# A change to a kernel

A Trainium2 kernel in Tile. Each change is traced through the code before it is run; then its result is given, and at the end why.

## The inputs

From the reference program:

~~~python
D_MODEL = 1024
BATCH = 1
SEQ = 1024
DEPTH = 1
N_META = 16
EPS = 1e-6
N_BRANCH = 4
POOL_WINDOWS = (2, 4, 8, 16)
POOL_GROUP = 64
POOL_W = POOL_GROUP * 4
MLA_HEADS = 8
QK_NOPE = 64
QK_ROPE = 32
V_DIM = 64
Q_RANK = 256
KV_RANK = 128
ROPE_THETA = 10000.0
MLA_W = MLA_HEADS * V_DIM
Q_BLOCK = 128
CONF_W = 256
CONF_K = 31
SC_W = 256
SC_K = 3
IN_SPLITS = (POOL_W, POOL_W,
             Q_RANK, KV_RANK, QK_ROPE, MLA_W,
             2 * CONF_W, CONF_W,
             3 * SC_W, SC_W,
             N_BRANCH * D_MODEL)
IN_W = sum(IN_SPLITS)
N_MEM = 256
D_MIX = D_MODEL
ML_HEADS = 4
ML_DH = D_MIX // 2 // ML_HEADS
ML_W = ML_HEADS * ML_DH
ML_CHUNK = 64
CONV_W = 4
FX_HEADS = 8
FX_DH = (D_MIX - ML_W) // FX_HEADS
FX_W = FX_HEADS * FX_DH
X_HEADS = 4
X_DH = D_MODEL // X_HEADS
D_FF = 4 * D_MODEL
IN_SIZES = (2 * ML_W, ML_W, ML_W, ML_HEADS, ML_HEADS, FX_W, FX_W, FX_W, FX_HEADS)
IN_COLS = 4 * ML_W + 2 * ML_HEADS + 3 * FX_W + FX_HEADS
def setup_inputs(seed=0):
    out = dict(first_inputs(seed))
    for name, value in second_inputs(seed + 1).items():
        if name != "x":
            out[name + "_2"] = value
    return out
def setup_inputs(seed=0):
    import zlib
    import numpy as np
    out = dict(_drawn_inputs(seed))
    spreads = {}
    factors = {'gate_bias': 8.0,
     'q_norm_g': 8.0,
     'kv_norm_g': 8.0,
     'conf_dw_b': 4.3,
     'conf_ln_g': 2.965,
     'conf_ln_b': 7.571,
     'ml_conv_b_2': 8.0,
     'ml_b_i_2': 64.0,
     'ml_b_f_2': 42.072,
     'fx_b_f_2': 34.928,
     'ln_x_2': 6.886,
     'ln_mem_2': 4.911}
    for name, (base, spread) in spreads.items():
        noise = np.random.default_rng([zlib.crc32(name.encode()), seed]).standard_normal(out[name].shape)
        drawn = base * np.exp(spread * noise) if base else spread * noise
        out[name] = __import__('jax').numpy.asarray(drawn.astype(out[name].dtype))
    for name, factor in factors.items():
        out[name] = (out[name] * factor).astype(out[name].dtype)
    return out
~~~

## The kernel

This version passes the check below. Parts that the changes do not touch are left out, as marked.

~~~python
import math
from contextlib import ExitStack
import numpy as np
import concourse.bass as bass
import concourse.tile as tile
from concourse import mybir
from concourse.masks import make_identity
F32 = mybir.dt.float32
F32R = mybir.dt.float32r
BF16 = mybir.dt.bfloat16
AF = mybir.ActivationFunctionType
ALU = mybir.AluOpType
AX = mybir.AxisListType
PSUM = bass.MemoryType.PSUM
DRAM = bass.MemoryType.DRAM
D = 1024
S = 1024
META = 16
L = S + META
EPS = 1e-6
NEG = -1.0e30
SLOTS = {"B": (1056, 38), "S2": (512, 14), "S1": (256, 10), "st": (16, 24), "P": (512, 8)}
PV, PG, CQ, CKV, KR, MG, CA, CGATE, CG, SB, SC, SX, SG, GL = (
    0, 256, 512, 768, 896, 928, 1440, 1696, 1952, 2208, 2464, 2720, 2976, 3232)
MQ, MK, MV, MO, MI, MF, FQ, FK, FV, FF = 0, 512, 1024, 1536, 2048, 2052, 2056, 2568, 3080, 3592
def pieces(n):
    k = -(-n // 512)
    base = (n // k) // 2 * 2
    out, o = [], 0
    for i in range(k):
        w = base if i < k - 1 else n - o
        out.append((o, w))
        o += w
    assert max(w for _, w in out) <= 512
    return out
def weave(main, fill):
    n = 0
    for i, m in enumerate(main):
        m()
        while n * len(main) < (i + 1) * len(fill):
            fill[n]()
            n += 1
    for f in fill[n:]:
        f()
def interleave(a, b):
    s = [((i + 0.5) / len(x), x[i]) for x in (a, b) for i in range(len(x))]
    return [f for _, f in sorted(s, key=lambda t: t[0])]
# ... lines 48 to 50 left out
    def __init__(self, eng, mem):
        self.eng, self.mem = eng, mem
    def __getattr__(self, f):
        fn = getattr(self.eng, f)
        def call(*args, **kw):
            ins = fn(*args, **kw)
            self.mem.touched(ins, args, kw)
            return ins
        return call
class Mem:
    def __init__(self, tc, sb, pp, last):
        self.tc, self.sb, self.pp = tc, sb, pp
        self.last = last
        self.now = 0
        self.owner = {}
        self.use = []
        self.slot_of = []
        self.log = []
        self.free = {c: list(range(n)) for c, (_, n) in SLOTS.items()}
        self.dies = {}
        self.first = {}
        self.pending = {}
        self.ring = 0
        if last is not None:
            for b, t in enumerate(last):
                self.dies.setdefault(t, []).append(b)
    def new(self, cls, dt, nm):
# ... lines 78 to 96 left out
        t = pool.tile([128, w], dt, tag=f"{cls}{s}", bufs=1, name=f"{nm}_{b}")
        self.owner[t.tensor.name] = b
        return t
    def touched(self, ins, args, kw):
# ... lines 101 to 107 left out
        for b in bufs:
# ... lines 109 to 112 left out
            if b in self.pending:
                self.tc.add_manual_dep(i, self.pending.pop(b), mybir.DependencyInfo(
# ... lines 115 to 122 left out
class X:
    def __init__(self, ker, nk, meta=False):
        self.ker, self.nk, self.t = ker, nk, {}
        self.n = (512 + (META if meta else 0), 512)
        self.off = (META if meta else 0, 0)
    def bufs(self, c, b):
        if (c, b) not in self.t:
            self.t[c, b] = tuple(self.ker.R(2 * self.n[c], nm) for nm in ("xh", "xl"))
        return self.t[c, b]
    def get(self, c, k):
        n = self.n[c]
        return tuple(t[:, (k % 2) * n:(k % 2) * n + n] for t in self.bufs(c, k // 2))
    def main(self, c, k):
        return tuple(t[:, self.off[c]:] for t in self.get(c, k))
    def tok(self, t, k):
        return tuple(v[:, 128 * (t % 4):128 * (t % 4) + 128] for v in self.main(t // 4, k))
class Panel:
    def __init__(self, ker, w, c0, x, evac, fin=None):
        self.ker, self.src, self.x, self.evac, self.fin = ker, (w, c0), x, evac, fin
        self.w, self.left = None, 2
    def step(self, c):
        k = self.ker
        if self.w is None:
            self.w = k.wT(*self.src)
        ps = k.ps()
        k.gemm_T(ps, self.w, self.x, c)
        self.evac(slice(512 * c, 512 * c + 512), ps)
        self.left -= 1
        if not self.left and self.fin is not None:
            self.fin()
    def steps(self):
        return [lambda: self.step(0), lambda: self.step(1)]
class Attend:
    def __init__(self, ker, c, scores, v, nm, bias, y, fin=None):
        self.ker, self.c, self.scores, self.v, self.nm, self.bias, self.y, self.fin = (
            ker, c, scores, v, nm, bias, y, fin)
        self.P = []
    def after(self, prev):
        s = [lambda: self.softmax(0), lambda: self.softmax(1)]
        if prev is not None:
            s += prev.rest()
        return s
    def rest(self):
        return [self.transposes, self.values]
    def softmax(self, j):
        k = self.ker
        act, dve, pool = k.act, k.dve, k.pool
        u = 2 * self.c + j
# ... lines 171 to 177 left out
        for i, (o, w) in enumerate(pc):
# ... lines 179 to 181 left out
            if self.bias is not None:
                m = p[:, o:o + w]
            elif i == len(pc) - 1:
                m = k.mask[:, 512 - w:]
            if m is not None:
# ... lines 187 to 190 left out
            pss.append(ps)
        dve.tensor_reduce(out=rs[:, 0:1], in_=mx[:, :len(pc)], axis=AX.X, op=ALU.max, negate=True)
        for i, (o, w) in enumerate(pc):
            act.activation(out=p[:, o:o + w], in_=pss[i], func=AF.Exp, bias=rs[:, 0:1], accum_out=sm[:, i:i + 1])
        if len(pc) > 1:
            dve.tensor_reduce(out=rs[:, 1:2], in_=sm[:, :len(pc)], axis=AX.X, op=ALU.add)
            dve.reciprocal(rs[:, 2:3], rs[:, 1:2])
        else:
# ... lines 199 to 201 left out
    def transposes(self):
        k, c, nm, P = self.ker, self.c, self.nm, self.P
        if nm:
            ps = k.ps()
            for j in range(2):
                k.tr(ps[:nm, j * 128:(j + 1) * 128], P[j][:, :nm])
            self.pm = (k.S1(dt=F32R)[:nm], k.S1(dt=F32R)[:nm])
            k.split_ps(self.pm[0], self.pm[1], ps[:nm, :256])
        self.PT = []
        for b in range(c + 1):
            th, tl = k.S2(dt=F32R), k.S2(dt=F32R)
            ps = k.ps()
            o = 0
            for kk in (2 * b, 2 * b + 1):
                for j in range(2):
                    if kk > 2 * c + j:
                        continue
                    k.tr(ps[:, o:o + 128], P[j][:, nm + kk * 128:nm + kk * 128 + 128])
                    o += 128
            k.split_ps(th[:, :o], tl[:, :o], ps[:, :o])
            self.PT.append((th[:, :256], tl[:, :256], 0))
            self.PT.append((th[:, 256:o], tl[:, 256:o], 512 - o))
        self.P = None
    def values(self):
        k, c, PT, V = self.ker, self.c, self.PT, self.v()
        ps = k.ps()
        h0, l0, _ = PT[0]
        k.mm(ps[:, :256], V[0], h0, True, False)
        if self.nm:
            k.mm(ps[:, :256], V[8], self.pm[0], False, False)
            k.mm(ps[:, :256], V[8], self.pm[1], False, False)
        for kk in range(1, 2 * c + 2):
            h, l, z = PT[kk]
            k.mm(ps[:, z:256], V[kk], h, False, False)
            k.mm(ps[:, z:256], V[kk], l, False, False)
        k.mm(ps[:, :256], V[0], l0, False, True)
        y = self.y()[:, 256 * c:256 * c + 256]
        t = k.S2()
        k.act.activation(out=t[:64, :256], in_=ps[64:128, :256], func=AF.Copy)
        k.act.activation(out=t[:64, 256:], in_=ps[:64, :256], func=AF.Copy)
        k.pool.tensor_tensor(out=y, in0=t[:64, :256], in1=t[:64, 256:], op=ALU.add)
        if self.fin is not None:
            self.fin()
class OutProj:
    def __init__(self, ker, x, w, resid, save, g, dst, post_g=None):
        self.ker, self.x, self.w, self.resid, self.save, self.g, self.dst = ker, x, w, resid, save, g, dst
        self.post_g, self.o, self.wt, self.done = post_g, {}, {}, set()
    def load(self, half):
        self.wt[half] = self.ker.tok_half(self.w, half)
    def tile(self, t, half):
        if (t, half) in self.done:
            return
        self.done.add((t, half))
        k = self.ker
        if half not in self.wt:
            self.load(half)
        ps = k.tok_tile(self.x, self.wt[half], t)
        if t not in self.o:
            self.o[t] = k.B(nm="o")
        k.act.activation(out=self.o[t][:, 512 * half:512 * half + 512], in_=ps, func=AF.Copy)
    def sums(self, c):
        k, o = self.ker, self.o
        for t in range(4 * c, 4 * c + 4):
            r = k.B(nm="res")
            k.sp.dma_start(r, self.resid[t])
            if self.post_g is not None:
                ss = k.st(1)
                k.sumsq(o[t], ss)
                rs = k.rstd(ss, D)
                k.dve.scalar_tensor_tensor(out=o[t], in0=o[t], scalar=rs, in1=self.gb, op0=ALU.mult, op1=ALU.mult)
            k.dve.tensor_tensor(out=o[t], in0=o[t], in1=r, op=ALU.add)
        return k.norm4([o[t] for t in range(4 * c, 4 * c + 4)], self.save, c)
    def run(self, fill):
        k = self.ker
        if self.post_g is not None:
            self.gb = k.B(nm="gb")
            k.sp.dma_start(self.gb, self.post_g.partition_broadcast(128))
        for t in range(8):
            self.tile(t, 0)
        for t in range(4):
            self.tile(t, 1)
        hn = self.sums(0)
        for t in range(4, 8):
            self.tile(t, 1)
        for f in k.to_T(hn, self.dst, 0, self.g):
            f()
        hn = self.sums(1)
        fill()
        for f in k.to_T(hn, self.dst, 1, self.g):
            f()
class Ker:
    def __init__(self, ctx, tc, a, out, last):
        self.tc, self.nc, self.a, self.out = tc, tc.nc, a, out
        nc = tc.nc
        self.sb = ctx.enter_context(tc.tile_pool(name="sb", bufs=1))
        pp = ctx.enter_context(tc.tile_pool(name="pp", bufs=1, space=PSUM))
        self.dr = ctx.enter_context(tc.tile_pool(name="dr", bufs=1, space=DRAM))
        self.mem = Mem(tc, self.sb, pp, last)
        self.pe, self.act, self.dve, self.pool, self.sp = (
            Eng(e, self.mem) for e in (nc.tensor, nc.scalar, nc.vector, nc.gpsimd, nc.sync))
        self.small = False
        self.lo = self.dve
        self.n = 0
    def name(self, s):
        self.n += 1
        return f"{s}_{self.n}"
    def B(self, dt=F32, w=1024, nm="b"):
        return self.mem.new("B", dt, nm)[:, :w]
    def R(self, w=1024, nm="r"):
        return self.mem.new("B", F32R, nm)[:, :w]
    def S2(self, w=512, dt=F32):
        return self.mem.new("S2", dt, "s2")[:, :w]
    def S1(self, w=256, dt=F32):
        return self.mem.new("S1", dt, "s1")[:, :w]
    def C(self, w, dt=F32, nm="c"):
        nm = self.name(nm)
        return self.sb.tile([128, w], dt, tag=nm, bufs=1, name=nm)
    def st(self, w=16):
        return self.mem.new("st", F32, "st")[:, :w]
    def ps(self):
        return self.mem.new("P", F32, "ps")
    def ws(self):
        return self.mem.new("B", F32, "ws")[:, :1024]
    def wr(self):
        return self.mem.new("B", F32R, "wr")[:, :1024]
    def split_sb(self, hi, lo, src):
        self.pool.tensor_scalar(out=hi, in0=src, scalar1=0.0, scalar2=1.0, op0=ALU.add, op1=ALU.mult)
        self.lo.tensor_tensor(out=lo, in0=src, in1=hi.bitcast(F32), op=ALU.subtract)
    def split_ps(self, hi, lo, src, scale=None):
        if scale is None:
            self.act.activation(out=hi, in_=src, func=AF.Copy)
            self.dve.tensor_tensor(out=lo, in0=src, in1=hi.bitcast(F32), op=ALU.subtract)
        else:
            self.act.activation(out=hi, in_=src, func=AF.Copy, scale=scale)
            self.dve.scalar_tensor_tensor(out=lo, in0=src, scalar=scale, in1=hi.bitcast(F32),
                                          op0=ALU.mult, op1=ALU.subtract)
    def mm(self, out, lhsT, rhs, start, stop):
        self.pe.matmul(out, lhsT, rhs, start=start, stop=stop)
    def mm3(self, out, ah, al, bh, bl, start, stop):
        self.mm(out, ah, bh, start, False)
        self.mm(out, ah, bl, False, False)
        self.mm(out, al, bh, False, stop)
    def tr(self, out, in_):
        p = in_.partition_size() if hasattr(in_, "partition_size") else in_.shape[0]
        self.pe.transpose(out, in_, self.ident[:p, :p])
    def wT(self, w, c0, nk=8, k0=0, n=128):
        m = 512 // n if self.small else 1024 // n
        out = []
        for a in range(0, nk, m):
            b = min(nk - a, m)
            s, h, l = (t[:, :b * n] for t in ((self.ws(), self.wr(), self.wr()) if b * n > 512 else
                                              (self.S2(), self.S2(dt=F32R), self.S2(dt=F32R))))
            self.sp.dma_start(s.rearrange("p (k c) -> p k c", k=b),
                              w[(k0 + a) * 128:(k0 + a + b) * 128, c0:c0 + n].rearrange("(k p) c -> p k c", p=128))
            self.split_sb(h, l, s)
            out += [(h[:, k * n:k * n + n], l[:, k * n:k * n + n]) for k in range(b)]
        return out
    def gemm_T(self, ps, w, x, c, o=0, n=512):
        for k, (wh, wl) in enumerate(w):
            xh, xl = x.get(c, k)
            self.mm3(ps[:, :n], wh, wl, xh[:, o:o + n], xl[:, o:o + n], k == 0, k == len(w) - 1)
    def rstd(self, ss, n, w=1):
        p = ss.shape[0]
        r = self.st(w)[:p]
        self.pool.tensor_scalar(out=r, in0=ss, scalar1=1.0 / n, scalar2=EPS, op0=ALU.mult, op1=ALU.add)
        r2 = self.st(w)[:p]
        self.pool.tensor_tensor(out=r2, in0=r, in1=self.mhalf[:p, :w], op=ALU.pow)
        return r2
    def sumsq(self, src, acc):
        j = self.junk[:src.shape[0], :src.shape[1]]
        self.act.activation(out=j, in_=src, func=AF.Square, accum_out=acc)
    def normalize(self, x):
        ss = self.st(1)
        self.sumsq(x, ss)
        r = self.rstd(ss, D)
        self.dve.tensor_scalar(out=x, in0=x, scalar1=r, scalar2=None, op0=ALU.mult)
    def to_T(self, hn, dst, c, g):
        def step(k):
            ps = self.ps()
            for j in range(4):
                self.tr(ps[:, j * 128:(j + 1) * 128], hn[j][:, k * 128:(k + 1) * 128])
            h, l = dst.main(c, k)
            self.split_ps(h, l, ps, g[:, k:k + 1])
        return [lambda k=k: step(k) for k in range(8)]
    def to_X(self, x):
        d = X(self, len(x))
        for c in range(2):
            for k, t in enumerate(x):
                h, l = d.get(c, k)
                self.split_sb(h, l, t[:, 512 * c:512 * c + 512])
        return d
# ... lines 393 to 428 left out
        ps = self.ps()
# ... lines 430 to 434 left out
    def block1(self):
        a, act, dve, pool = self.a, self.act, self.dve, self.pool
        w_in = a["w_in"][0]
        hT = self.hT = X(self, 8, True)
        def load(c):
            hn = []
            for j in range(4):
                i = 4 * c + j
                x = self.B(nm="x")
                self.sp.dma_start(x, a["x"][0, i * 128:(i + 1) * 128])
                hn.append(x)
            return hn
# ... lines 447 to 489 left out
        def latent_T(c):
            for b in range(3):
                ps = self.ps()
                for j in range(4):
                    self.tr(ps[:, j * 128:(j + 1) * 128], ln[4 * c + j][:, b * 128:(b + 1) * 128])
                if b < 2:
                    self.split_ps(*cqT.get(c, b), ps, qg[:, b:b + 1])
                else:
                    o = META + 512 * c
                    self.split_ps(ckvT[0][:, o:o + 512], ckvT[1][:, o:o + 512], ps, kg[:, 0:1])
# ... lines 500 to 558 left out
        def gate(f):
            self.sp.dma_start(mgd[f], self.silu_proj(MG + f * 128))
        weave([lambda i=i: latent(i) for i in range(4)], self.to_T(x1, hT, 1, g))
# ... lines 562 to 575 left out
        for key, t in hT.t.items():
            keep[key] = []
            for v in t:
                d = self.dr.tile(list(v.shape), F32, name=(nm := self.name("hs")), tag=nm)
# ... lines 580 to 583 left out
        def reload(c):
            for b in range(4):
                for v, d in zip(hT.bufs(c, b), keep[c, b]):
                    self.pool.dma_start(v, d)
# ... lines 588 to 617 left out
            def keys(i, o, n):
                wkh, wkl = d["wkv"]
                d["k"] = kT[2 * (p % 2):2 * (p % 2) + 2]
                ps = self.ps()
                self.mm3(ps[:, :n], wkh[:, hs], wkl[:, hs], ckvT[0][:, o:o + n], ckvT[1][:, o:o + n],
                         True, True)
                for e in range(2):
                    self.split_ps(d["k"][e][0][:64, o:o + n], d["k"][e][1][:64, o:o + n], ps[64 * e:64 * e + 64, :n])
# ... lines 626 to 694 left out
                def scores(ps, u, o, w, e=e, d=d):
                    q, k = d["q"][e], d["k"][e]
                    qs = slice(128 * u, 128 * u + 128)
                    self.mm3(ps, q[0][:, qs], q[1][:, qs], k[0][:, o:o + w], k[1][:, o:o + w], True, True)
# ... lines 699 to 718 left out
    def w1(self, c0):
        return self.wT(self.a["w_in"][0], c0)
    def proj(self, c0, full=False, w=None):
        w = w or self.w1(c0)
        if full:
            cut = ((0, 0, 264, 0), (0, 264, 264, 264), (1, 0, 512, 528))
        else:
            cut = ((0, META, 512, 0), (1, 0, 512, 512))
        for c, o, n, dst in cut:
            ps = self.ps()
            self.gemm_T(ps, w, self.hT, c, o, n)
            yield dst, n, ps[:, :n]
    def silu_proj(self, c0, w=None):
        t = self.B(nm="silu")
        for o, n, ps in self.proj(c0, w=w):
            self.act.activation(out=t[:, o:o + n], in_=ps, func=AF.Silu)
        return t
# ... lines 736 to 775 left out
    def finish(self, y, g):
        for f in range(2):
            self.dve.tensor_tensor(out=y[f], in0=y[f], in1=g[f], op=ALU.mult)
        return self.to_X(y)
    def pool_branch(self):
# ... lines 781 to 783 left out
        def values(f, w):
            v = self.B(w=L, nm="pv")
            for o, n, ps in self.proj(PV + 128 * f, True, w):
                act.activation(out=v[:, o:o + n], in_=ps, func=AF.Copy)
            return v
# ... lines 789 to 813 left out
        def mix(f, w, x):
            y = self.B(nm="py")
            for c in range(2):
                ps = self.ps()
                sl = slice(512 * c, 512 * c + 512)
                self.mm3(ps, *w, x[0][:, sl], x[1][:, sl], True, True)
                act.activation(out=y[:, sl], in_=ps, func=AF.Copy, scale=ps_col[:, f:f + 1])
            return y
        v1 = values(1, self.w1(PV + 128))
# ... lines 823 to 831 left out
    def sc_branch(self):
# ... lines 833 to 835 left out
        for f in range(2):
            u = self.B(w=L, nm="scu")
            for o, n, ps in self.proj(SC + 128 * f, True):
                act.activation(out=u[:, o:o + n], in_=ps, func=AF.Copy)
            for o, n, ps in self.proj(SX + 128 * f, True):
                dve.tensor_tensor(out=u[:, o:o + n], in0=ps, in1=u[:, o:o + n], op=ALU.mult)
            yy = self.B(nm="scy")
# ... lines 843 to 852 left out
    def conf_a(self):
        y, z = [], []
        cut = ((0, 0, 264, 0), (0, 264, 264, 264), (1, 0, 512, 528))
        def step(f, c0, i):
            if f == 0 and c0 == CGATE and i == 0:
                z.extend(self.B(w=L, nm="cz") for _ in range(2))
            if i == 0:
# ... lines 860 to 866 left out
            else:
                self.dve.scalar_tensor_tensor(out=zz, in0=zz, scalar=1.0, in1=ps, op0=ALU.add, op1=ALU.mult)
        st = [lambda f=f, c0=c0, i=i: step(f, c0, i) for f in range(2) for c0 in (CGATE, CA) for i in range(3)]
        return y, z, st
    def conf_conv(self, conf):
# ... lines 872 to 887 left out
    def conf_b(self, conf):
# ... lines 889 to 896 left out
            yh.append(h)
            yl.append(l)
        mu = self.B(nm="mu")
        for c in range(2):
            sl = slice(512 * c, 512 * c + 512)
            ps = self.ps()
            for f in range(2):
                self.mm(ps, self.ones_r, yh[f][:, sl], f == 0, False)
                self.mm(ps, self.ones_r, yl[f][:, sl], False, f == 1)
            act.activation(out=mu[:, sl], in_=ps, func=AF.Copy, scale=1.0 / 256)
        g = [self.silu_proj(CG, wg[0])]
        sq = []
        for f in range(2):
            dve.tensor_tensor(out=y[f], in0=y[f], in1=mu, op=ALU.subtract)
            t = self.B(nm="sq")
            act.activation(out=t, in_=y[f], func=AF.Square)
            h, l = self.R(), self.R()
            self.split_sb(h, l, t)
            sq.append((h, l))
        var = mu
        for c in range(2):
            sl = slice(512 * c, 512 * c + 512)
            ps = self.ps()
            for f in range(2):
                self.mm(ps, self.ones_r, sq[f][0][:, sl], f == 0, False)
                self.mm(ps, self.ones_r, sq[f][1][:, sl], False, f == 1)
            dve.tensor_scalar(out=var[:, sl], in0=ps, scalar1=1.0 / 256, scalar2=EPS, op0=ALU.mult, op1=ALU.add)
        g.append(self.silu_proj(CG + 128, wg[1]))
        act.activation(out=var, in_=var, func=AF.Sqrt)
        dve.reciprocal(var, var)
        for f in range(2):
            dve.tensor_tensor(out=y[f], in0=y[f], in1=var, op=ALU.mult)
            act.activation(out=y[f], in_=y[f], func=AF.Silu, scale=lg[:, f:f + 1], bias=lb[:, f:f + 1])
        return self.finish(y, g)
    def tok_half(self, w, half):
        wt = []
        for k in range(0, 8, 2):
            s = self.ws()
            self.sp.dma_start(s.rearrange("p (k c) -> p k c", k=2),
                              w[k * 128:(k + 2) * 128, 512 * half:512 * half + 512]
                              .rearrange("(k p) c -> p k c", p=128))
            h, l = self.R(nm="wh"), self.R(nm="wl")
            self.split_sb(h, l, s)
            wt += [(h[:, :512], l[:, :512]), (h[:, 512:], l[:, 512:])]
        return wt
    def tok_tile(self, x, wt, t):
        ps = self.ps()
        for k in range(8):
            self.mm3(ps, *x.tok(t, k), *wt[k], k == 0, k == 7)
        return ps
    def norm4(self, x, save, c):
        hn = []
        for j in range(4):
            if save is not None:
                self.sp.dma_start(save[4 * c + j], x[j])
            ss = self.st(1)
            self.sumsq(x[j], ss)
            r = self.rstd(ss, D)
            h = self.B(nm="hn")
            self.dve.tensor_scalar(out=h, in0=x[j], scalar1=r, scalar2=None, op0=ALU.mult)
            hn.append(h)
        return hn
    def dram_tiles(self, n, shape, dt=F32):
        return [self.dr.tile(shape, dt, name=(nm := self.name("dr")), tag=nm) for _ in range(n)]
    def mem_kv(self, part):
        a = self.a
        w = a["w_xkv_2"][0]
        mt = []
        out = self.dram_tiles(2, [128, 1024])
        if part == 0:
            self.mk = out
        else:
            self.mv = out
        def norm():
            hn = []
            for i in range(2):
                x = self.B(nm="mem")
                self.sp.dma_start(x, a["mem_2"][0, i * 128:(i + 1) * 128])
                self.normalize(x)
                hn.append(x)
            g = self.col["ln_mem_2"]
            for k in range(8):
                if k % 4 == 0:
                    h, l = self.R(nm="mmh"), self.R(nm="mml")
                ps = self.ps()
                for i in range(2):
                    self.tr(ps[:, i * 128:(i + 1) * 128], hn[i][:, k * 128:(k + 1) * 128])
                sl = slice(256 * (k % 4), 256 * (k % 4) + 256)
                self.split_ps(h[:, sl], l[:, sl], ps[:, :256], g[:, k:k + 1])
                mt.append((h[:, sl], l[:, sl]))
        def keys(f):
            ps = self.ps()
            for k, (wh, wl) in enumerate(self.wT(w, f * 128)):
                self.mm3(ps[:, :256], wh, wl, *mt[k], k == 0, k == 7)
            t = self.S1()
            self.act.activation(out=t, in_=ps[:, :256], func=AF.Copy)
            self.sp.dma_start(self.mk[f // 4][:, 256 * (f % 4):256 * (f % 4) + 256], t)
        pss = []
        def values(half, k):
            if k == 0:
                pss[:] = self.ps(), self.ps()
            for j, (wh, wl) in enumerate(self.wT(w, 1024 + 512 * half, nk=2, k0=k, n=512)):
                for t in range(2):
                    sl = slice(128 * t, 128 * t + 128)
                    self.mm3(pss[t], mt[k + j][0][:, sl], mt[k + j][1][:, sl], wh, wl, k + j == 0, k + j == 7)
            if k == 6:
                for t in range(2):
                    v = self.S2()
                    self.act.activation(out=v, in_=pss[t], func=AF.Copy)
                    self.sp.dma_start(self.mv[t][:, 512 * half:512 * half + 512], v)
        return [norm] + ([lambda f=f: keys(f) for f in range(8)] if part == 0 else
                         [lambda h=h, k=k: values(h, k) for h in range(2) for k in range(0, 8, 2)])
    def gates2(self):
        a, act, dve = self.a, self.act, self.dve
# ... lines 1011 to 1021 left out
        def mul(c):
            ps = self.ps()[:16]
            self.gemm_T(ps, [(wh[:, 16 * k:16 * k + 16], wl[:, 16 * k:16 * k + 16]) for k in range(8)], self.h2, c)
            t = self.S2()[:16]
            act.activation(out=t, in_=ps, func=AF.Copy)
            ps = self.ps()[:, :64]
            for j in range(4):
                self.tr(ps[:, 16 * j:16 * j + 16], t[:, 128 * j:128 * j + 128])
            dve.tensor_tensor(out=z[:, 4 * c:4 * c + 4], in0=ps.rearrange("p (t c) -> p t c", t=4),
                              in1=b.rearrange("p (o c) -> p o c", o=1).to_broadcast([128, 4, 16]), op=ALU.add)
        return mul, lambda: self.gates2_rest(z)
    def gates2_rest(self, z):
        act, dve, pool = self.act, self.dve, self.pool
# ... lines 1035 to 1050 left out
        ps = self.ps()[:, :96]
        self.mm(ps, self.tri_r, qh, True, False)
        for s in range(1, 8):
            for v in (qh, ql):
                self.mm(ps[:, 12 * s:], self.ones_r, v[:, :96 - 12 * s], False, False)
        self.mm(ps, self.tri_r, ql, False, True)
        cs = self.cs = self.C(96)
        act.activation(out=cs, in_=ps, func=AF.Copy)
        c3 = cs.rearrange("p (t c) -> p t c", t=8)
        u = self.u = self.C(96)
# ... lines 1061 to 1064 left out
        for c in range(2):
            ps = self.ps()
            for j in range(4):
                t = 4 * c + j
                self.tr(ps[:12, 128 * j:128 * j + 128], u[:, 12 * t:12 * t + 12])
            act.activation(out=rows[:, 512 * c:512 * c + 512], in_=ps[:12], func=AF.Copy)
        mx = self.B(nm="gmx")[:4]
        dve.tensor_tensor_scan(mx, rows[:4], rows[:4], 0.0, ALU.max, ALU.max)
# ... lines 1073 to 1078 left out
        ps = self.ps()[:, :32]
# ... lines 1080 to 1090 left out
        def copy(nm):
            def f(sl, ps):
                if nm not in r:
                    r[nm] = self.B(nm="m" + nm)
                act.activation(out=r[nm][:, sl], in_=ps, func=AF.Copy)
            return f
        def gate(sl, ps):
            if "o" not in r:
                r["o"] = self.B(nm="mo")
            o = r["o"][:, sl]
            act.activation(out=o, in_=ps, func=AF.Tanh, scale=0.5)
            pool.tensor_scalar(out=o, in0=o, scalar1=0.5, scalar2=0.5, op0=ALU.mult, op1=ALU.add)
# ... lines 1103 to 1118 left out
        def vals():
            r["V"] = []
            for b in range(2):
                ps = self.ps()
                for j in range(4):
                    t = 4 * b + j
                    self.tr(ps[:, j * 128:(j + 1) * 128], r["v"][:, t * 128:(t + 1) * 128])
                v = self.R(4 * 258, nm="mv").rearrange("p (t c) -> p t c", t=4)
                self.split_ps(v[:, :, :128], v[:, :, 130:], ps.rearrange("p (t c) -> p t c", t=4))
                dve.tensor_copy(v[:, :, 128:130], self.ones_r.bitcast(F32)[:, :8].rearrange("p (t c) -> p t c", t=4))
                r["V"] += [v[:, j] for j in range(4)]
        ps = [Panel(self, w, MQ + 128 * h, self.h2, copy("zq"), lambda: conv("q", h)),
              Panel(self, w, MK + 128 * h, self.h2, copy("zk"), lambda: conv("k", 4 + h)),
              Panel(self, w, MV + 128 * h, self.h2, copy("v")),
              Panel(self, w, MO + 128 * h, self.h2, gate)]
        return ps, vals, r
    def ml_head(self, h, r):
        act, dve, pool = self.act, self.dve, self.pool
        W = {}
        g = {}
        def start():
            mb, me, mo = self.B(nm="mb"), self.B(nm="me"), self.S2()
            self.sp.dma_start(mb, self.negM[h].partition_broadcast(128))
            mb4 = mb.rearrange("p (t c) -> p t c", t=4)
            pool.affine_select(out=me.rearrange("p (t c) -> p t c", t=4), in_=mb4, pattern=[[0, 4], [1, 256]],
                               compare_op=ALU.is_ge, fill=NEG, base=0, channel_multiplier=-1)
            pool.affine_select(out=mo.rearrange("p (t c) -> p t c", t=4), in_=mb4[:, :, 128:],
                               pattern=[[0, 4], [1, 128]], compare_op=ALU.is_ge, fill=NEG, base=0,
                               channel_multiplier=-1)
            g.update(mb=mb, me=me, mo=mo, num=self.B(nm="num"), den=self.st(8))
# ... lines 1149 to 1206 left out
    def ml_out(self, h, num, o):
        dve = self.dve
        g = self.col["ml_norm_2"]
        for b in range(2):
            ps = self.ps()
            for j in range(4):
                t = 4 * b + j
                self.tr(ps[:, j * 128:(j + 1) * 128], num[:, t * 128:(t + 1) * 128])
            sl = slice(512 * b, 512 * b + 512)
            dve.scalar_tensor_tensor(out=o[:, sl], in0=ps, scalar=g[:, h:h + 1], in1=o[:, sl], op0=ALU.mult,
                                     op1=ALU.mult)
        self.sp.dma_start(self.cat[h], o)
    def fx_proj(self, p):
# ... lines 1220 to 1222 left out
        A, Z = slice(0, 64), slice(64, 128)
        def q(sl, ps):
            if "q" not in r:
                r["q"] = [self.R(nm="fq"), self.R(nm="fq")]
            for e, (hp, lp) in enumerate(((A, Z), (Z, A))):
                act.activation(out=r["q"][e][hp, sl], in_=ps[hp], func=AF.Copy, scale=0.125)
                dve.scalar_tensor_tensor(out=r["q"][e][lp, sl], in0=ps[hp], scalar=0.125,
                                         in1=r["q"][e][hp, sl].bitcast(F32), op0=ALU.mult, op1=ALU.subtract)
        def k(sl, ps):
            if "k" not in r:
                r["k"] = [self.R(nm="fk"), self.R(nm="fk")]
                r["kl"] = self.R(nm="fkl")
            for e, (hp, lp) in enumerate(((A, Z), (Z, A))):
                act.activation(out=r["k"][e][hp, sl], in_=ps[hp], func=AF.Copy)
                dve.tensor_tensor(out=r["kl"][hp, sl], in0=ps[hp], in1=r["k"][e][hp, sl].bitcast(F32),
                                  op=ALU.subtract)
                dve.tensor_copy(r["k"][e][lp, sl], r["k"][e][hp, sl].bitcast(F32))
        def v(sl, ps):
            if "vt" not in r:
                r["vt"] = self.B(nm="fvt")
                r["v"] = [[], []]
            act.activation(out=r["vt"][:, sl], in_=ps, func=AF.Copy)
        def vals(b):
            ps = self.ps()
            for j in range(4):
                t = 4 * b + j
                self.tr(ps[:, j * 128:(j + 1) * 128], r["vt"][:, t * 128:(t + 1) * 128])
            t = self.R(nm="fv").rearrange("p (t c) -> p t c", t=8)
            self.split_ps(t[:, :, :64], t[:, :, 64:], ps.rearrange("p (t c) -> p t c", t=8))
            for e in range(2):
                r["v"][e] += [t[:, 2 * j + e] for j in range(4)]
# ... lines 1254 to 1257 left out
    def fx_heads(self, p, r, prev, fin):
# ... lines 1259 to 1261 left out
        def start(e):
            if e == 0:
                y["y"] = self.B(nm="fy")
            y[e] = self.B(nm="ncb")
            self.sp.dma_start(y[e], self.negc[2 * p + e].partition_broadcast(128))
# ... lines 1267 to 1269 left out
            def scores(ps, u, o, w, e=e, hr=hr):
                qs = slice(128 * u, 128 * u + 128)
                self.mm(ps, r["q"][e][:, qs], r["k"][e][:, o:o + w], True, False)
                self.mm(ps, r["q"][e][hr, qs], r["kl"][hr, o:o + w], False, True)
            def bias(u, d, e=e, h=h):
                n = 128 * (u + 1)
                pool.tensor_scalar(out=d, in0=y[e][:, :n], scalar1=self.cs[:, 12 * u + 4 + h:12 * u + 5 + h], scalar2=1.0,
                                   op0=ALU.add, op1=ALU.mult)
                pool.affine_select(out=d[:, n - 128:], in_=d[:, n - 128:], pattern=[[-1, 128]],
                                   compare_op=ALU.is_ge, fill=NEG, base=0, channel_multiplier=1)
# ... lines 1280 to 1285 left out
        return st, prev
    def cross(self, first):
        act, dve, pool = self.act, self.dve, self.pool
        qT = self.xq
# ... lines 1290 to 1320 left out
        def transposes(d):
            d["ph"], d["pl"] = self.R(nm="xph"), self.R(nm="xpl")
            for kt in range(2):
                ps = self.ps()
                for u in range(4):
                    self.tr(ps[:, u * 128:(u + 1) * 128], d["p"][:, 256 * u + 128 * kt:256 * u + 128 * kt + 128])
                sl = slice(512 * kt, 512 * kt + 512)
                self.split_ps(d["ph"][:, sl], d["pl"][:, sl], ps)
        def values(h, c, d):
            for f in range(2):
                ps = self.ps()
                vs = slice(256 * h + 128 * f, 256 * h + 128 * f + 128)
                for kt in range(2):
                    sl = slice(512 * kt, 512 * kt + 512)
                    self.mm3(ps, V[kt][0][:, vs], V[kt][1][:, vs], d["ph"][:, sl], d["pl"][:, sl], kt == 0, kt == 1)
                self.split_ps(*oT.get(c, 2 * h + f), ps)
# ... lines 1337 to 1348 left out
    def xq_panel(self, f):
        t = (self.R(nm="xqh"), self.R(nm="xql"))
        self.xq.append(t)
        return Panel(self, self.a["w_xq_2"][0], 128 * f, self.h3,
                     lambda sl, ps: self.split_ps(t[0][:, sl], t[1][:, sl], ps, 0.0625))
    def ff1_panel(self, f):
        act, dve, pool = self.act, self.dve, self.pool
        h, l = self.R(nm="uh"), self.R(nm="ul")
        def evac(sl, ps):
            e = self.S2()
            act.activation(out=e, in_=ps, func=AF.Relu)
            pool.tensor_tensor(out=e, in0=e, in1=e, op=ALU.mult)
            act.activation(out=h[:, sl], in_=e, func=AF.Copy)
            dve.tensor_tensor(out=l[:, sl], in0=e, in1=h[:, sl].bitcast(F32), op=ALU.subtract)
        return Panel(self, self.a["w_ff1_2"][0], 128 * f, self.h4, evac), (h, l)
    def ffn(self, x, first):
        dve = self.dve
        w2 = self.a["w_ff2_2"][0]
        G = 2
        for b in range(32 // G):
            u = []
            for i in range(G):
                f = G * b + i
                if f < len(first):
                    u.append(first[f])
                else:
                    pn, t = self.ff1_panel(f)
                    for st in pn.steps():
                        st()
                    u.append(t)
            wt = []
            for i in range(G):
                f = G * b + i
# ... lines 1382 to 1384 left out
                self.split_sb(h, l, s)
                wt.append((h, l))
            for t in range(8):
                ts_ = slice(128 * t, 128 * t + 128)
                for half in range(2):
                    hs = slice(512 * half, 512 * half + 512)
                    ps = self.ps()
                    for i in range(G):
                        self.mm3(ps, u[i][0][:, ts_], u[i][1][:, ts_], wt[i][0][:, hs], wt[i][1][:, hs],
                                 i == 0, i == G - 1)
                    dve.tensor_tensor(out=x[t][:, hs], in0=ps, in1=x[t][:, hs], op=ALU.add)
                if b == 32 // G - 1:
                    self.final(x[t], t)
    def final(self, x, t):
        ss = self.st(1)
        self.sumsq(x, ss)
        r = self.rstd(ss, D)
        self.dve.scalar_tensor_tensor(out=x, in0=x, scalar=r, in1=self.lnf, op0=ALU.mult, op1=ALU.mult)
        self.sp.dma_start(self.out[0, t * 128:(t + 1) * 128], x)
    def wr2(self):
        return self.R(nm="w2")
    def run(self):
# ... lines 1407 to 1409 left out
        self.h2 = X(self, 8)
        x1 = self.dram_tiles(8, [128, 1024])
        xin = [a["x"][0, t * 128:(t + 1) * 128] for t in range(8)]
        op = OutProj(self, self.m, a["w_o"][0], xin, x1, self.col["ln1_2"], self.h2, a["post_norm_g"][0])
        mul, rest = self.gates2()
        pn, vals, r = self.ml_proj(0)
        def fill():
            mul(0)
            for q in pn[:3]:
                q.step(0)
        op.run(fill)
        mul(1)
        for q in pn[:3]:
# ... lines 1423 to 1426 left out
        vals()
        self.cat = self.dram_tiles(8, [128, 1024])
        late = []
        for h in range(4):
            self.mem.ring = 6 if h < 3 else 0
            st = self.ml_head(h, r)
            main = st[:2] + late[:1] + st[2:4] + late[1:2] + st[4:6] + late[2:] + st[6:-3]
            late = st[-3:]
            if h < 3:
                pn, vals, r = self.ml_proj(h + 1)
                fill = [f for q in pn for f in q.steps()] + [vals]
            else:
                fill, r = self.fx_proj(0)
            weave(main, fill)
        prev = None
        cat = X(self, 8)
        x2 = self.dram_tiles(8, [128, 1024])
        self.h3 = X(self, 8)
        op = OutProj(self, cat, a["w_out_2"][0], x1, x2, self.col["ln_x_2"], self.h3)
        for p in range(4):
            def fin(c, y, p=p):
                if p < 3:
                    if c == 3:
                        self.sp.dma_start(self.cat[4 + p], y)
                elif c % 2:
                    self.split_sb(*cat.get(c // 2, 7), y[:, 256 * (c - 1):256 * (c + 1)])
            main, prev = self.fx_heads(p, r, prev, fin)
            main = main[:2] + late[:1] + main[2:4] + late[1:2] + main[4:6] + late[2:] + main[6:]
            late = []
            if p < 3:
                fill, r = self.fx_proj(p + 1)
                self.small = True
                weave(main, fill)
                self.small = False
                continue
            def load(c, k):
                s = self.ws()
                n = 2 if k < 6 else 1
                for j in range(n):
                    self.sp.dma_start(s[:, 512 * j:512 * j + 512], self.cat[k + j][:, 512 * c:512 * c + 512])
                if n == 2:
                    self.split_sb(*cat.bufs(c, k // 2), s)
                else:
                    self.split_sb(*cat.get(c, k), s[:, :512])
            main += prev.rest()
            n = len(main) - 7
            self.small = True
            weave(main[:n], [lambda c=c, k=k: load(c, k) for c in range(2) for k in range(0, 8, 2)]
                       + [lambda: op.load(0)])
            self.small = False
            weave(main[n:], [lambda t=t: op.tile(t, 0) for t in range(4)])
        self.xq = []
        first = [None] * 3
        def fill():
            for f in range(3):
                first[f] = self.xq_panel(f)
                first[f].step(0)
        op.run(fill)
        for q in first:
            q.step(1)
        oT, late = self.cross(first)
        self.h4 = X(self, 8)
        op = OutProj(self, oT, a["w_xo_2"][0], x2, None, self.col["ln2_2"], self.h4)
        for f in late:
            f()
        pn = []
        def fill():
            for f in range(2):
                pn.append(self.ff1_panel(f))
                pn[f][0].step(0)
        op.run(fill)
        for q, _ in pn:
            q.step(1)
        self.lnf = self.B(nm="lnf")
        self.sp.dma_start(self.lnf, a["ln_f_2"].partition_broadcast(128))
        self.ffn(op.o, [t for _, t in pn])
def build(tc, a, out, last=None):
    with ExitStack() as ctx:
        k = Ker(ctx, tc, a, out, last)
        k.run()
        if last is None:
            raise Stop(k.mem.use, k.mem.log)
def lifetimes(make):
    try:
        make(None)
    except Stop as e:
        return e.args[0]
_INS = ["x", "meta_tokens", "pre_norm_g", "w_in", "gate_bias", "pool_w", "pool_scale", "w_out_pool", "q_norm_g",
        "w_uq", "kv_norm_g", "w_ukv", "w_out_mla", "conf_dw_w", "conf_dw_b", "conf_ln_g", "conf_ln_b", "w_out_conf",
        "sc_dw_w", "w_out_sc", "w_o", "post_norm_g", "mem_2", "ln1_2", "w_in_2", "ml_conv_w_2", "ml_conv_b_2",
        "ml_b_i_2", "ml_b_f_2", "ml_norm_2", "fx_b_f_2", "w_out_2", "ln_x_2", "ln_mem_2", "w_xq_2", "w_xkv_2",
        "w_xo_2", "ln2_2", "w_ff1_2", "w_ff2_2", "ln_f_2"]
def rope_consts():
    inv = (1.0 / (np.float32(10000.0) ** (np.arange(0, 32, 2, dtype=np.float32) / np.float32(32)))).astype(np.float32)
    ang = np.arange(L, dtype=np.float32)[:, None] * inv[None, :]
    cos, sin = np.cos(ang).astype(np.float32), np.sin(ang).astype(np.float32)
# ... lines 1523 to 1533 left out
def kernel(**inputs):
# ... lines 1535 to 1538 left out
    def make(last):
        nc = _bacc.Bacc("TRN2", target_bir_lowering=False, num_devices=1)
        a = {n: nc.dram_tensor(f"in_{n}_dram", v.shape, mybir.dt.from_np(v.dtype), kind="ExternalInput").ap()
             for n, v in given.items()}
        out = nc.dram_tensor("out_0_dram", (1, S, D), F32, kind="ExternalOutput").ap()
        with tile.TileContext(nc, schedule_with_timeline_sim=True) as tc:
            build(tc, a, out, last)
        return nc
# ... lines 1547 to 1550 left out
~~~

## The check

Each version is built for the chip and then run in the instruction-level simulator with its race detector on. The run must end, and the outputs must be finite and agree with the reference within bounds. A version can fail by a data race, a semaphore race, a deadlock, NaN or inf, wrong values, a read of memory that it has not written, or a refusal by the build. The simulator fills memory that was never written with NaN and refuses most reads of bytes that still belong to an earlier tile. Tile gives a tile its slot at its first write; tiles of one tag take their slots in the order in which the code first writes them, while other ready work may be reordered; a deadlock over slots is found when the kernel is built. The race detector takes semaphore waits and drains, with what follows from them, as order. Queue order serves between TensorE's matmuls and transposes, except in the row-tile case below; on another engine it does not order a compute instruction's write after an earlier compute instruction's read, whatever the distance. It also counts as data races, when nothing orders them, two engines on one PSUM bank and 32-partition quadrant, reads included; two matmuls from different row tiles of one tiling mode into one bank and quadrant; and two Pool instructions in which different Q7 cores both read or both write the same 16 partitions, the cores being counted from each operand's start partition. A wait on an engine's compute instruction covers its earlier compute instructions. Most reads of SBUF or PSUM bytes last written under another tensor's name are refused, padding included.

## Change 1, to the kernel above

~~~diff
--- before.py
+++ after.py
@@ -245,20 +245,31 @@
 class OutProj:
     def __init__(self, ker, x, w, resid, save, g, dst, post_g=None):
         self.ker, self.x, self.w, self.resid, self.save, self.g, self.dst = ker, x, w, resid, save, g, dst
-        self.post_g, self.o, self.wt, self.done = post_g, {}, {}, set()
+        self.post_g, self.o, self.wt, self.part = post_g, {}, {}, {}
     def load(self, half):
         self.wt[half] = self.ker.tok_half(self.w, half)
+    def begin(self, t):
+        k = self.ker
+        ps = k.tok_tile(self.x, self.wt[0], t, 0, 7)
+        s = k.S2()
+        k.act.activation(out=s, in_=ps, func=AF.Copy)
+        self.part[t] = k.dram_tiles(1, [128, 512])[0]
+        k.sp.dma_start(self.part[t], s)
     def tile(self, t, half):
-        if (t, half) in self.done:
-            return
-        self.done.add((t, half))
         k = self.ker
         if half not in self.wt:
             self.load(half)
-        ps = k.tok_tile(self.x, self.wt[half], t)
+        first = half == 0 and t in self.part
+        ps = k.tok_tile(self.x, self.wt[half], t, 7 if first else 0)
         if t not in self.o:
             self.o[t] = k.B(nm="o")
-        k.act.activation(out=self.o[t][:, 512 * half:512 * half + 512], in_=ps, func=AF.Copy)
+        o = self.o[t][:, 512 * half:512 * half + 512]
+        if first:
+            s = k.S2()
+            k.sp.dma_start(s, self.part[t])
+            k.dve.tensor_tensor(out=o, in0=ps, in1=s, op=ALU.add)
+        else:
+            k.act.activation(out=o, in_=ps, func=AF.Copy)
     def sums(self, c):
         k, o = self.ker, self.o
         for t in range(4 * c, 4 * c + 4):
@@ -939,10 +950,10 @@
             self.split_sb(h, l, s)
             wt += [(h[:, :512], l[:, :512]), (h[:, 512:], l[:, 512:])]
         return wt
-    def tok_tile(self, x, wt, t):
+    def tok_tile(self, x, wt, t, k0=0, k1=8):
         ps = self.ps()
-        for k in range(8):
-            self.mm3(ps, *x.tok(t, k), *wt[k], k == 0, k == 7)
+        for k in range(k0, k1):
+            self.mm3(ps, *x.tok(t, k), *wt[k], k == k0, k == k1 - 1)
         return ps
     def norm4(self, x, save, c):
         hn = []
@@ -1469,12 +1480,13 @@
                 else:
                     self.split_sb(*cat.get(c, k), s[:, :512])
             main += prev.rest()
-            n = len(main) - 7
-            self.small = True
-            weave(main[:n], [lambda c=c, k=k: load(c, k) for c in range(2) for k in range(0, 8, 2)]
-                       + [lambda: op.load(0)])
-            self.small = False
-            weave(main[n:], [lambda t=t: op.tile(t, 0) for t in range(4)])
+            for k in range(0, 8, 2):
+                load(0, k)
+            op.load(0)
+            fill = [lambda t=t: op.begin(t) for t in range(4)]
+            fill += [lambda k=k: load(1, k) for k in range(0, 8, 2)]
+            fill += [lambda t=t: op.begin(t) for t in range(4, 8)]
+            weave(main, fill)
         self.xq = []
         first = [None] * 3
         def fill():
~~~

### Trace

1. Hunks in order.
 - `OutProj.__init__`: the `done` set goes; dict `part` comes.
 - `begin(t)`: new. One PSUM tile (class P), one S2 tile, one DRAM tile [128, 512], and a DMA into it.
 - `tile(t, half)`: loses the `done` guard. For half 0 with a partial it runs k = 7 only, loads the partial into an S2 tile and adds it on VectorE into `o`.
 - `tok_tile`: gains `k0`, `k1`, which set the trip range and the start/stop flags.
 - `Ker.run`, p = 3: `load(0, k)` for k = 0, 2, 4, 6 and `op.load(0)` now run before the weave. The fill becomes begin 0..3, load(1, 0..6), begin 4..7, woven over all of `main`. `small` stays False, and `tile(t, 0)` for t = 0..3 no longer runs there.

2. `tok_tile` by hand. `begin(0)` gives k = 0..6, with start at k = 0 and stop at k = 6. Each call takes a new 512-column fp32 bank, so the first matmul clears the bank's bits and the others add. In `tile(0, 0)` the range is 7..7: `mm3` issues start True, then two False, the last with stop. Calls in `tile` without a partial keep k = 0..7 and their old flags. The sum of the two parts is all eight terms, up to fp32 rounding. This closes.

3. Operands. The ScalarE copy reads PSUM and writes S2 in SBUF. The VectorE add has one PSUM input (`ps`) and one SBUF input (`s`), so it respects the limit of one PSUM tensor input. Both SBUF operands start at partition 0. The DMA goes SBUF to DRAM and back, 128 by 512 fp32 on both sides, with PSUM not involved. All legal.

4. Name and order of the partial. `self.part[t]` is written by the DMA in `begin(t)`. All eight begins are in the fill, and `weave` drains the remaining fill before it returns. `op.run` with `tile(t, 0)` comes after. Tile tracks the write and the read of that DRAM tile and puts the wait. This closes.

5. `done` removed. Before, `tile(t, 0)` was called in the weave and again in `run`, so the guard mattered. Now `run` calls every (t, half) once: half 0 for 0..7, half 1 for 0..3 and then 4..7. The other OutProj objects do the same. Nothing is repeated.

6. k = 7 of `cat`. It is written by `fin` for p = 3 when c is odd, through `split_sb(*cat.get(c // 2, 7), ...)`. `begin` reads k up to 6: for t = 0..3 from c = 0, for t = 4..7 from c = 1. `load(0, 6)` has n = 1 and writes the k = 6 half of `cat.bufs(0, 3)`; `begin` never touches the k = 7 half. The k = 7 read happens in `op.run`, after the last `prev.rest()`. This closes for k = 7.

7. Sources of k = 0..6. `load(0, k)` reads `self.cat[k + j][:, 0:512]`.
 - cat[0..3] come from `ml_out`. The last head's `late` steps are woven into `main` at p = 0, so they are traced by then.
 - cat[4] and cat[5] come from `fin` of p = 0 and p = 1.
 - cat[6] comes from `fin` of p = 2. When is that store traced?

8. `fin` for p = 2: `if c == 3: self.sp.dma_start(self.cat[4 + p], y)`. It is called at the end of `Attend.values`. The store takes the whole `y`, so the c = 3 Attend that carries it must be the last to add columns. `Attend.after(prev)` lists the Attend's own two softmax steps and then `prev.rest()`, i.e. the previous Attend's transposes and values. The last Attend of a pair therefore has its rest pending. `main, prev = self.fx_heads(p, r, prev, fin)` hands it on, and only for p = 3 does `main += prev.rest()` flush it. The body of `fx_heads` is partly left out, but its `prev` parameter and return, with this flush, place pair 2's last values among pair 3's main steps.

9. Old order: `load(0, 6)` was the fourth of nine fill items. `weave` calls `m()` first and issues fill item n while n * len(main) < (i + 1) * 9. Item index 3 needs (i + 1) * 9 > 3 * n_main, i.e. more than a third of the steps of `main[:n]`. With two heads of four Attends each `main` is roughly thirty steps, so that is some nine steps in. By then the first Attend of pair 3 had run softmax 0, softmax 1 and pair 2's transposes and values, and cat[6] was stored.

10. New order: the loop `for k in range(0, 8, 2): load(0, k)` stands after `main` is formed but before `weave(main, fill)`. `main` is a list of closures; none has been called. Trips: k = 0 reads cat[0], cat[1]; k = 2 reads cat[2], cat[3]; k = 4 reads cat[4], cat[5]; k = 6 reads cat[6][:, 0:512]. cat[6] is a tile of `dram_tiles(8, [128, 1024])` with its own tag, and its only printed writer is the p = 2 `fin`. At this trip that writer has not been issued.

11. Could Tile move the read behind the later write? Dependencies follow the traced order: the read comes first, so the later store becomes a write after a read and is held behind it. No schedule repairs it. The loaded `s[:, :512]` would then go through `split_sb` into cat block k = 6 for c = 0, and the matmuls of begin 0..3 would use it.

12. cat[4] and cat[5]: pair 0's rest ran in pair 1's main and pair 1's in pair 2's, both woven earlier. `load(1, 6)` is fill item 7 of twelve, past half of `main`, after pair 2's values. Only `load(0, 6)` is early.

13. Space. The c = 0 cat tiles (8 B) and the weights (8 B) now live from the start of the weave, while the four `o` tiles leave its tail. The B class has 38 slots and softmax's own buffers are left out, so no total can be formed. S2 gains one short tile per begin beside at most eight `PT` tiles at c = 3, within 14 by the printed lines.

14. Ranking. The read of cat[6] before its only write is certain on every schedule. The simulator finds memory that was never written there; NaN further on would be its consequence. A build that stops at the read is a lesser possibility, as is a B shortage. The forecast is a failure by an unwritten read.

Verdict before the run: it reads memory that it has not written, or goes out of bounds (chance of passing: 6 in 100).

### Result

The version produced NaN or inf.

~~~text
NonfiniteError: dr_60_10537 has 65536 nan elements, 100%
~~~

## Trying a fix

Step 10 found it: 65536 is 128 × 512, the size of the slice `cat[6][:, 0:512]` that `load(0, 6)` reads, and the tile `dr_60_10537` is `cat[6]`. Only `load(0, 6)` and its dependent begins must follow pair 2's values; other early loads can stay.

~~~diff
--- before.py
+++ after.py
@@ -1481,11 +1481,15 @@
                     self.split_sb(*cat.get(c, k), s[:, :512])
             main += prev.rest()
-            for k in range(0, 8, 2):
+            for k in range(0, 6, 2):
                 load(0, k)
             op.load(0)
-            fill = [lambda t=t: op.begin(t) for t in range(4)]
+            n = len(main) // 3
+            for m in main[:n]:
+                m()
+            fill = [lambda: load(0, 6)]
+            fill += [lambda t=t: op.begin(t) for t in range(4)]
             fill += [lambda k=k: load(1, k) for k in range(0, 8, 2)]
             fill += [lambda t=t: op.begin(t) for t in range(4, 8)]
-            weave(main, fill)
+            weave(main[n:], fill)
         self.xq = []
         first = [None] * 3
~~~

The passing kernel issued `load(0, 6)` after (len(main) - 7) // 3 + 1 steps; the patch waits for at least len(main) // 3 + 1, never fewer, so `cat[6]` is stored. Every begin follows it in the fill. Storage in B starts no earlier than in the version that already built. The denser fill shifts S2 and PSUM use against left-out softmax buffers, and a hidden fault later in the run remains possible; both seem lesser risks. Chance of passing: 85 in 100.

The patched version passed the check.

The run confirms that moving `load(0, 6)` and the begins behind the first third of `main` cures the fault; the patched version was not run on a chip. The early steps lose their woven fill, while the partials and the other early loads stay. "Only `load(0, 6)` and its dependent begins" is too narrow: `load(1, 6)` reads cat[6] as well, and it already stood late enough. The count 65536 fits the slice `cat[6][:, 0:512]` that `load(0, 6)` reads; `dr_60_10537` is the tile `cat[6]`, the 60th name that the kernel draws.

## Why change 1 failed

The check's rule decides: the simulator fills memory that was never written with NaN, so a load must be traced after its source's store. The passing kernel met this by position, with `load(0, 6)` woven more than a third into `main[:n]`.

A chip would be harmed: by the code's order it loads stale DRAM bytes into cat block 6 (not run).

The trace in hindsight. Steps 8 and 10 decided it: p = 2's store is pending in `prev` while `load(0, 6)` is called outside the weave. Step 14 and the verdict forecast the failure as a read of unwritten memory; the run reports it as NaN, which step 14 had named only as a consequence of that read. Recounted: load index 3 of 9 needs over a third of the steps, `load(1, 6)` is index 7 of 12, and PT holds 8 S2 tiles at c = 3. Steps 8 and 9 rested on the left-out body of `fx_heads` for the position of the last values; the pass of the patched version, which waits past a third of `main`, agrees with them but does not fix the exact step. The doubt of step 13 about B slots and the build doubt of step 14 are settled: the failing version was built and ran, and the patched version keeps the partials and also fits.

To carry over. When loads are hoisted out of a woven list of closures, find the closure that stores each source and confirm it has already been called. A step handed on through `prev` counts as not run until the next list reaches it.
